# A change to a kernel

A Trainium2 kernel in raw Bass. Each change is traced through the code before it is run; then its result is given, and at the end why.

## The inputs

From the reference program:

~~~python
D_MODEL = 1024
BATCH = 1
SEQ = 512
DEPTH = 1
D_CONV = D_MODEL
CONV_K = 3
HEAD_DIM = 64
N_HEADS = D_MODEL // HEAD_DIM
N_KV_HEADS = 4
GROUP = N_HEADS // N_KV_HEADS
D_ATTN = N_HEADS * HEAD_DIM
D_KV = N_KV_HEADS * HEAD_DIM
WINDOW = 128
BLOCK = 128
ROPE_THETA = 10000.0
D_FF = 2816
N_MOD = 9
EPS = 1e-6
ADA_INIT = 0.5
NEG_INF = -1e30
IN_SPLITS = [D_CONV, D_CONV, D_CONV, D_ATTN, D_KV, D_KV, D_MODEL, D_MODEL]
IN_OFFSETS = [int(o) for o in np.cumsum(IN_SPLITS)[:-1]]
D_IN = int(sum(IN_SPLITS))
MEM_LEN = 256
MIX_WIDTH = D_MODEL
HGRN_WIDTH = MIX_WIDTH // 2
MLSTM_WIDTH = MIX_WIDTH - HGRN_WIDTH
HGRN_HEADS = 4
HGRN_HEAD_DIM = HGRN_WIDTH // HGRN_HEADS
MLSTM_HEADS = 4
MLSTM_HEAD_DIM = MLSTM_WIDTH // MLSTM_HEADS
CONV_WIDTH = 5
XATTN_HEADS = 4
XATTN_HEAD_DIM = D_MODEL // XATTN_HEADS
D_FF_2 = 4 * D_MODEL
CHUNK = 64
NORM_EPS = 1e-6
MLSTM_FGATE_BIAS = 3.0
D_IN_2 = 5 * HGRN_WIDTH + 4 * MLSTM_WIDTH + 4 * MLSTM_HEADS
_drawn_inputs = setup_inputs
def setup_inputs(seed=0):
    out = dict(first_inputs(seed))
    for name, value in second_inputs(seed + 1).items():
        if name != "x":
            out[name + "_2"] = value
    return out
def setup_inputs(seed=0):
    import zlib
    import numpy as np
    out = dict(_drawn_inputs(seed))
    spreads = {}
    factors = {'g_ffn1': 5.853,
     'sinks': 8.0,
     'g_ffn2': 6.203,
     'norm_xattn_2': 8.0,
     'norm_mem_2': 7.83,
     'hgrn_norm_2': 2.776,
     'mlstm_conv_b_2': 8.0,
     'mlstm_norm_2': 3.161,
     'norm_mlp_2': 6.451}
    for name, (base, spread) in spreads.items():
        noise = np.random.default_rng([zlib.crc32(name.encode()), seed]).standard_normal(out[name].shape)
        drawn = base * np.exp(spread * noise) if base else spread * noise
        out[name] = __import__('jax').numpy.asarray(drawn.astype(out[name].dtype))
    for name, factor in factors.items():
        out[name] = (out[name] * factor).astype(out[name].dtype)
    return out
~~~

## The kernel

This version passes the check below. Parts that the changes do not touch are left out, as marked.

~~~python
from contextlib import ExitStack
import numpy as np
import concourse.bass as bass
from concourse import mybir
ALU = mybir.AluOpType
ACT = mybir.ActivationFunctionType
AX_X = mybir.AxisListType.X
F32 = mybir.dt.float32
F32R = mybir.dt.float32r
U8 = mybir.dt.uint8
P = 128
S = 512
D = 1024
DC = D // P
NB = S // P
EPS = 1e-6
# ... lines 17 to 24 left out
NH2 = 4
# ... lines 26 to 29 left out
MLP_PARTS = 4
# ... lines 31 to 33 left out
V_FFN_LEN = 2 * (FF // P) + len(FF_PARTS) * DC
# ... lines 35 to 39 left out
V_FFN = (0, V_WO + DC)
V_GATE = V_FFN[1] + V_FFN_LEN
V_HG = V_GATE + 1
V_ML = V_HG + 5 * NH2
# ... lines 44 to 47 left out
V_XO = V_XQ + DC
V_MLP = V_XO + DC
# ... lines 50 to 52 left out
ADA_PART = (16, 36, 56, 72)
# ... lines 54 to 57 left out
    part = v // 24
    base, k, gu = ADA_HEAD_N + PART_LEN * part, v - 24 * part, 2 * FF_PARTS[part]
    return base + 2 * k if k < gu + ADA_TAIL else base + gu + ADA_TAIL + k
def raw_of_ada(a):
    if a < ADA_HEAD_N:
        return a
    part = sum(a >= start for start in ADA_PART[1:])
    return ADA_HEAD_N + PART_LEN * part + 2 * (a - ADA_PART[part]) + 1
def chunks_of(v):
    return FF_PARTS[2] if any(base + 60 <= v < base + V_FFN_LEN for base in V_FFN) else DC
# ... lines 68 to 74 stand in the diff
        where[name] = at
# ... lines 76 to 80 left out
CON, N_CON = columns(("ident", P), ("ones", P), ("rot", P), ("tri", 2 * P), ("win", 2 * P), ("sel", 8 * P))
SUM, NEG_MAX, SINK, DEN, RDEN, ROW_MAX = range(6)
def build(nc, x_in, mem_in, vec_in, con_in, rope_in, mask_in, w8_in, w6_in, out):
    with ExitStack() as ctx:
        def sb(name, shape, dt=F32):
            return ctx.enter_context(nc.sbuf_tensor(name, shape, dt))
        def sem(name):
            return ctx.enter_context(nc.semaphore(name))
        bank = [ctx.enter_context(nc.psum_tensor(f"bank{i}", [P, S], F32)) for i in range(8)]
# ... lines 90 to 92 left out
        xT = sb("xT", [P, DC, S])
        hhi = sb("hhi", [P, DC, S], F32R)
        hlo = sb("hlo", [P, DC, S], F32R)
# ... lines 96 to 103 left out
        gscale = sb("gscale", [P, 9 * DC])
        cact = sb("cact", [P, DC])
        zero_col = sb("zero_col", [P, 1])
        eps_col = sb("eps_col", [P, 1])
        neg_b_in = sb("neg_b_in", [P, 36])
# ... lines 109 to 114 stand in the diff
        square_sum = sb("square_sum", [P, S])
        rstd = sb("rstd", [P, S])
        normed = [sb(f"normed{i}", [P, S]) for i in range(2)]
        gate_in = [sb(f"gate_in{i}", [P, S]) for i in range(2)]
        opnd = [sb(f"opnd{i}", [P, S]) for i in range(2)]
# ... lines 120 to 142 left out
        hg = [{n: place(S) for n in ("q", "f0", "k0", "f1", "k1", "g", "v")} for _ in range(2)]
        q_fwd = place(S)
        fprod = [place(S) for _ in range(2)]
# ... lines 146 to 151 stand in the diff
        neg_m = [place(S) for _ in range(2)]
# ... lines 153 to 158 left out
        row = {n: place(S) for n in ("ig", "z", "t", "lf", "cum0", "cum1", "a")}
# ... lines 160 to 168 left out
        ones = con[:, CON["ones"]:CON["ones"] + P]
# ... lines 170 to 173 left out
        def vcol(name, i=0, rows=P):
            return vec[0:rows, VEC[name] + i:VEC[name] + i + 1]
# ... lines 176 to 187 left out
        unit_done = sem("unit_done")
        evac = [sem(f"evac{i}") for i in range(2)]
# ... lines 190 to 192 left out
        setup_v = sem("setup_v")
        setup_a = sem("setup_a")
        mods_done = sem("mods_done")
        sq_done, sq_added, sum_done = sem("sq_done"), sem("sq_added"), sem("sum_done")
        rstd_ln, rstd_done = sem("rstd_ln"), sem("rstd_done")
        normed_done, h_hi, h_ready = sem("normed_done"), sem("h_hi"), sem("h_ready")
        op_src, op_hi, op_ready = sem("op_src"), sem("op_hi"), sem("op_ready")
        rot_done, rope_mul, rope_done = sem("rot_done"), sem("rope_mul"), sem("rope_done")
        vT_done, vtok_done = sem("vT_done"), sem("vtok_done")
        conv_step, pad_done = sem("conv_step"), sem("pad_done")
# ... lines 203 to 207 left out
        gate_chain, acol_done = sem("gate_chain"), sem("acol_done")
        sig_done, fk_done = sem("sig_done"), sem("fk_done")
        lev_done, lev_taken, decay, sc_taken = sem("lev_done"), sem("lev_taken"), sem("decay"), sem("sc_taken")
        o2_done, hsq_done, hsum_done, hln_done, hrs_done, hnorm_t = (
            sem("o2_done"), sem("hsq_done"), sem("hsum_done"), sem("hln_done"), sem("hrs_done"), sem("hnorm_t"))
# ... lines 213 to 219 stand in the diff
            if n == N_FFN1:
# ... lines 221 to 228 stand in the diff
        def norm_src(n, c):
# ... lines 230 to 235 stand in the diff
        def view(first, *dims):
            return bass.AP(first.tensor, first.offset, [first.ap[0], *dims])
# ... lines 238 to 251 left out
        def unit_groups():
            out = []
            for h in range(NH2):
                nxt = range(V_HG + 5 * (h + 1), V_HG + 5 * (h + 2)) if h + 1 < NH2 else range(V_ML, V_ML + 5)
                out.append(("hg", h, list(nxt)))
            for h in range(NH2):
# ... lines 258 to 263 stand in the diff
            return view(t[:, (S // 2, 2 * S)[dr]:(S // 2, 2 * S)[dr] + 1], [S, 2], [1, S // 2])
# ... lines 265 to 315 left out
        def _(pool):
            pool.dma_start(xT[:], x_in).then_inc(x_landed, 16)
# ... lines 318 to 324 stand in the diff
                    pool.dma_start(memT, mem_in).then_inc(mem_landed, 16)
                for c in range(1, DC - 1):
                    pool.wait_ge(sq_done, DC * n + c + 1)
                    if c > 1:
# ... lines 329 to 334 stand in the diff
            def split(v, dv=0, u=None, du=0):
# ... lines 336 to 341 left out
            def split_next(v):
                if nxt[0] <= v + 1 < V_END:
                    split(v + 1)
                    nxt[0] = v + 2
            def norm_square(n, c):
                w = width(n)
                x_ready(act, n, c)
                if c == 0 and n > 0:
                    act.wait_ge(sum_done, n)
                if c > 2:
                    act.wait_ge(sq_added, (DC - 2) * n + c - 2)
                dst = square_sum if c == 0 else square[c % 2]
                nc.scalar.activation(dst[:, 0:w], norm_src(n, c), ACT.Square).then_inc(sq_done, 1)
            def norm_stats(n, start=0):
# ... lines 356 to 372 stand in the diff
                                         bias=shift(n, c)).then_inc(h_hi, 1)
            def operand_hi(j, c):
                nc.scalar.activation(ghi[:, c, :], opnd[j % 2][:], ACT.Copy).then_inc(op_hi, 1)
            def evacuate(v, out_ap, func, bias=None, scale=1.0, n=S):
                b = bank[v % 2][:, 0:n]
                if bias is None:
                    nc.scalar.activation(out_ap, b, func, scale=scale).then_inc(evac[v % 2], 1)
                else:
                    nc.scalar.activation(out_ap, b, func, bias=bias, scale=scale).then_inc(evac[v % 2], 1)
            def swiglu(f):
                base, j0 = V_FFN[f], J_FFN[f]
                for part, kc in enumerate(FF_PARTS):
# ... lines 385 to 408 left out
                    body(kc // 2 - 1, True)
# ... lines 410 to 415 stand in the diff
            nc.scalar.activation(cact[:], vec[:, VEC["c"]:VEC["c"] + DC], ACT.Silu).then_inc(cact_ready, 1)
            act.wait_ge(setup_v, 1)
            nc.scalar.activation(lbt[:, 1, :], lbt[:, 0, :], ACT.Exp).then_inc(setup_a, 1)
# ... lines 419 to 502 left out
            for c in range(DC):
                split_next(V_WO + c)
                if c > 0:
                    norm_square(N_FFN2, c - 1)
# ... lines 507 to 528 stand in the diff
                    h = (v - V_HG) // 5
                    act.wait_ge(vT_done, 2 + h + 1)
                    nc.scalar.activation(hg[h % 2]["v"], bank[5][:], ACT.Copy).then_inc(vtok_done, 1)
                elif v >= V_ML and (v - V_ML) % 4 == 2:
                    h = (v - V_ML) // 4
                    act.wait_ge(vT_done, 2 + NH2 + h + 1)
                    nc.scalar.activation(ml[h % 2]["v"], bank[4][:], ACT.Copy).then_inc(vtok_done, 1)
            def group_unit(v):
                if v < V_ML:
# ... lines 538 to 591 stand in the diff
            def take_scores(h, z, dst):
                act.wait_ge(lev_done, ITEMS * h + z + 1)
                src = bank[2 + z % 2][:].rearrange("p (a t) -> p a t", t=S // 2)
# ... lines 595 to 689 left out
# ... lines 690 to 704 stand in the diff
                    v = V_MLP + DC + c
                    if c < DC - 1 or not last:
# ... lines 707 to 718 stand in the diff
# ... lines 719 to 725 left out
            def split_next(v):
                if nxt[0] <= v + 1 < V_END:
                    split(v + 1)
                    nxt[0] = v + 2
            def stt(out_ap, in0, scalar, in1, op0, op1):
                return nc.vector.scalar_tensor_tensor(out=out_ap, in0=in0, scalar=scalar, in1=in1, op0=op0, op1=op1)
            def norm(n):
                w = width(n)
                dve.wait_ge(rstd_done, n + 1)
                def rest(c):
                    dve.wait_ge(h_hi, H_AT[n] + c + 1)
                    hi, lo = h_out(n, c)
                    stt(lo, normed[c % 2][:, 0:w], shift(n, c), hi.bitcast(F32), ALU.add,
                        ALU.subtract).then_inc(h_ready, 1)
                for c in range(DC):
                    if n in H_AT:
                        if c >= 2:
                            rest(c - 2)
                        if H_AT[n] + c >= 2:
                            dve.wait_ge(h_ready, H_AT[n] + max(c - 1, 0))
# ... lines 746 to 756 stand in the diff
                nc.vector.tensor_tensor(lo[:, c, :], opnd[j % 2][:] if src is None else src,
                                        hi[:, c, :].bitcast(F32), ALU.subtract).then_inc(op_ready, 1)
            def residual(v, c, scale=None, dv=0):
                dve.wait_ge(unit_done, v + 1 + 4 * dv)
# ... lines 761 to 783 left out
            def swiglu(f):
                base, j0 = V_FFN[f], J_FFN[f]
                for part, kc in enumerate(FF_PARTS):
# ... lines 787 to 823 left out
# ... lines 824 to 836 stand in the diff
            nc.vector.tensor_tensor(lbt[:, 0, :], lbv, lbv, ALU.subtract).then_inc(setup_v, 1)
            nc.vector.tensor_scalar(neg_b_in[:], vec[:, VEC["b_in"]:VEC["b_in"] + 36], -1.0, None, ALU.mult)
            nc.vector.tensor_scalar(neg_sink[:], vec[:, VEC["sinks"]:VEC["sinks"] + N_Q], -1.0, None,
                                    ALU.mult).then_inc(setup_v, 1)
# ... lines 841 to 843 left out
            nc.vector.tensor_tensor(lbt[:, 0, :], lbt[:, 1, :], lbt[:, 2, :], ALU.mult).then_inc(setup_v, 1)
            dve.wait_ge(setup_v, 4)
            nc.vector.tensor_tensor(lbs[:, 0, :], lbt[:, 0, :], lbt[:, 0, :], ALU.subtract).then_inc(setup_v, 1)
            dve.wait_ge(setup_v, 5)
# ... lines 848 to 853 stand in the diff
            with dve.Fori(1, ADA_HEAD_N // 4) as i:
# ... lines 855 to 1005 left out
            for c in range(DC):
                split_next(V_WO + c)
# ... lines 1008 to 1025 stand in the diff
                dve.wait_ge(gate_chain, chain[0])
            link(stt(R["lf"], R["z"], 0.0, R["t"], ALU.min, ALU.subtract))
            split_next(V_HG)
            for dr in range(2):
                rev = (lambda t: t) if dr == 0 else (lambda t: t[:, ::-1])
                a_row = R["a"] if dr == 0 else R["z"]
                if dr == 1:
                    split_next(V_HG + 1)
                link(nc.vector.tensor_tensor_scan(rev(R[f"cum{dr}"]), rev(R["lf"]), rev(R["lf"]), 0.0, ALU.add, ALU.bypass))
                link(nc.vector.tensor_tensor(a_row, R["ig"], R[f"cum{dr}"], ALU.subtract))
# ... lines 1036 to 1054 stand in the diff
                n, blk = S >> (m + 1), 1 << m
# ... lines 1056 to 1065 left out
            def hg_item(h, z):
# ... lines 1067 to 1081 left out
                dve.wait_ge(decay, EVENTS * h + 3 + m)
# ... lines 1083 to 1099 stand in the diff
                            nc.vector.tensor_tensor(q_fwd, s["q"], s["f0"], ALU.mult).then_inc(decay, 1)
                        hg_item(h, 2 * sl)
                        split_next(v)
                        if sl == 1 and h > 0:
                            operand_lo(J_Y2 + h - 1, h - 1)
                        if sl < 4:
# ... lines 1106 to 1119 stand in the diff
                        dve.wait_ge(op_ready, J_Y2 + NH2)
                    for tap in range(5):
                        w = vcol("mconv_w", DC * tap + 4 * k + h)
                        src = s[t][:, tap:tap + S]
                        if tap == 0:
                            ins = nc.vector.tensor_scalar(dmat[k], src, w, None, ALU.mult)
                        else:
                            dve.wait_ge(tap_done, 10 * h + 5 * k + tap)
                            ins = stt(dmat[k], src, w, dmat[k], ALU.mult, ALU.add)
                        ins.then_inc(tap_done, 1)
# ... lines 1130 to 1137 stand in the diff
                    if y >= 2:
# ... lines 1139 to 1148 left out
                for y in range(2 * NB):
# ... lines 1150 to 1157 left out
                    dve.wait_ge(s_mul, 8 * h + y + 1)
# ... lines 1159 to 1165 stand in the diff
                    ins.then_inc(ml_step, 1)
# ... lines 1167 to 1193 left out
            for c in range(DC + 4):
# ... lines 1195 to 1200 left out
                if c >= 5 and c % 2 == 1:
                    x_output((c - 5) // 2)
                    for e in range(2):
                        dve.wait_ge(pv_out, 16 + (c - 5) // 2 + 1)
# ... lines 1205 to 1219 stand in the diff
                for c in range(DC):
                    v = V_MLP + DC + c
# ... lines 1222 to 1228 stand in the diff
        @block.tensor
        def _(pe):
            def unit(v, src, dv=0, n=S, first=None, rows=None):
                kc = chunks_of(v)
                hi, lo = src
                pe.wait_ge(w_split, v + 1 + 4 * dv)
                if v >= 2 or not isinstance(dv, int):
                    pe.wait_ge(evac[v % 2], v // 2 + 2 * dv)
                wh, wl = whi[v % 2], wlo[v % 2]
                outs = ((bank[v % 2], 0),) if rows is None else rows
                for dst, off in outs:
                    m = P if rows is None else 8
                    for c in range(kc):
                        if first is not None:
                            pe.wait_ge(first[0], first[1] + c + 1)
                        ws = slice(c * P + off, c * P + off + m)
                        nc.tensor.matmul(dst[0:m, 0:n], wh[:, ws], hi[:, c, :], start=c == 0, stop=False)
                        nc.tensor.matmul(dst[0:m, 0:n], wh[:, ws], lo[:, c, :], start=False, stop=False)
                        ins = nc.tensor.matmul(dst[0:m, 0:n], wl[:, ws], hi[:, c, :], start=False, stop=c == kc - 1)
                ins.then_inc(unit_done, 1)
            def unit_part(v, src, c0, c1):
                hi, lo = src
                if c0 == 0:
                    pe.wait_ge(w_split, v + 1)
                    pe.wait_ge(evac[v % 2], v // 2)
                wh, wl, dst = whi[v % 2], wlo[v % 2], bank[v % 2]
                for c in range(c0, c1):
                    ws = slice(c * P, (c + 1) * P)
                    nc.tensor.matmul(dst[:], wh[:, ws], hi[:, c, :], start=c == 0, stop=False)
                    nc.tensor.matmul(dst[:], wh[:, ws], lo[:, c, :], start=False, stop=False)
                    ins = nc.tensor.matmul(dst[:], wl[:, ws], hi[:, c, :], start=False, stop=c == DC - 1)
                if c1 == DC:
                    ins.then_inc(unit_done, 1)
            H, G, M = (hhi, hlo), (ghi, glo), (mem_hi, mem_lo)
            def ada(a, da=0):
                pe.wait_ge(ada_step, DC * (a + 1) + DC * da)
                col = slice(a + da, a + da + 1) if isinstance(da, int) else bass.ds(a + da, 1)
# ... lines 1266 to 1276 stand in the diff
                for part, kc in enumerate(FF_PARTS):
                    v0, j1, a0 = base + 24 * part, j0 + 8 * part, ADA_PART[part]
# ... lines 1279 to 1372 left out
            for c in range(2 * DC):
                unit(V_AP + c, H if c % 2 == 0 else G, first=(op_ready, J_O) if c == 1 else None)
            for c in range(DC):
# ... lines 1376 to 1401 stand in the diff
                    ins = nc.tensor.matmul(bank[3][:, at_:at_ + 8],
                                           row["a" if dr == 0 else "z"][0:8, b * P:(b + 1) * P],
# ... lines 1404 to 1455 left out
            def head_sum(h):
# ... lines 1457 to 1459 left out
                nc.tensor.matmul(bank[4][:], ones, square[0][:], start=True, stop=True).then_inc(hsum_done, 1)
            for kind, h, units in unit_groups():
                units = list(units)
# ... lines 1463 to 1472 stand in the diff
# ... lines 1473 to 1537 left out
            for c in range(DC + 4):
# ... lines 1539 to 1554 left out
                if c >= 4 and c % 2 == 0:
# ... lines 1556 to 1561 left out
                                                   x_probT[:, kb, :], start=kb == 0, stop=kb == 1)
# ... lines 1563 to 1577 stand in the diff
# ... lines 1578 to 1608 left out
    return np.stack(units, axis=1).reshape(-1, *units[0].shape[1:])
# ... lines 1610 to 1621 left out
    for part, (gu, down) in enumerate(swiglu(a["w1_gu"][0], a["w1_down"][0])):
# ... lines 1623 to 1645 left out
    for part in range(MLP_PARTS):
# ... lines 1647 to 1654 left out
    b_in = a["b_in_2"][0]
# ... lines 1656 to 1677 left out
~~~

## The check

Each version is built for the chip and then run in the instruction-level simulator with its race detector on. The run must end, and the outputs must be finite and agree with the reference within bounds. A version can fail by a data race, a semaphore race, a deadlock, NaN or inf, wrong values, a read of memory that it has not written, or a refusal by the build. The simulator fills memory that was never written with NaN and refuses most reads of bytes that still belong to an earlier tile.

## Change 1, to the kernel above

~~~diff
--- before.py
+++ after.py
@@ -68,7 +68,8 @@
 J_FFN = (0, 46)
 J_Y, J_O, J_M = 22, 30, 38
 J_Y2, J_XO, J_MLP = 68, 76, 84
-N_FFN1, N_MIX, N_FFN2, N_FINAL, N_MIX2, N_MEM, N_XATTN, N_MLP, N_OUT = range(9)
+N_FFN1, N_MIX, N_FFN2, N_FINAL, N_MEM, N_XATTN, N_MLP, N_OUT, N_MIX2 = range(9)
+GAIN = {N_FFN1: 0, N_MIX: 1, N_FFN2: 2, N_FINAL: 3, N_MIX2: 4, N_MEM: 5, N_XATTN: 6, N_MLP: 7, N_OUT: 8}
 def columns(*names):
     at, where = 0, {}
     for name, n in names:
@@ -109,6 +110,8 @@
         lbs = sb("lbs", [P, 2, 8])
         lbt = sb("lbt", [P, 3, 8])
         neg_sink = sb("neg_sink", [P, N_Q])
+        fin_mix = sb("fin_mix", [P, 2, DC])
+        eps2_col = sb("eps2_col", [P, 1])
         stat = sb("stat", [P, 2, 6, 4])
         acol = sb("acol", [P, 2, NB, 8])
         square = [sb(f"square{i}", [P, S]) for i in range(2)]
@@ -146,6 +149,7 @@
         scT = place(NB * (S + P))
         ml = [{"q": place(S + 4), "k": place(S + 4), "v": place(S), "o": place(S)} for _ in range(2)]
         gate_rows = place(S)
+        fsq_sum, fsq = q_fwd, fprod
         assert at[0] <= WORK
         at[0] = 0
         ml_q, ml_k = place(S), place(S)
@@ -213,7 +217,9 @@
         tap_done, qk_done, bc_done, bc_out = sem("tap_done"), sem("qk_done"), sem("bc_done"), sem("bc_out")
         pair_done, d_arg, d_exp, s_mul, s_done = sem("pair_done"), sem("d_arg"), sem("d_exp"), sem("s_mul"), sem("s_done")
         nd_done, abs_done, ml_step = sem("nd_done"), sem("abs_done"), sem("ml_step")
-        relu_done = sem("relu_done")
+        fsq_done, fsq_added, fsum_done, fr_ln, fr_done = (
+            sem("fsq_done"), sem("fsq_added"), sem("fsum_done"), sem("fr_ln"), sem("fr_done"))
+        unit_in = sem("unit_in")
         out_v, stored = sem("out_v"), sem("stored")
         block = ctx.enter_context(nc.Block())
         def x_ready(eng, n, c):
@@ -221,8 +227,6 @@
                 return eng.wait_ge(x_landed, 16)
             if n == N_MEM:
                 return eng.wait_ge(mem_landed, 16)
-            if n == N_MIX2:
-                return eng.wait_ge(normed_done, DC * N_FINAL + c + 1)
             v = {N_MIX: V_MIX - DC, N_FFN2: V_WO, N_FINAL: V_GATE - DC, N_XATTN: V_WO2, N_MLP: V_XO,
                  N_OUT: V_END - DC}[n] + c
             eng.wait_ge(evac[v % 2], v // 2 + 1)
@@ -230,6 +234,9 @@
             return memT[:, c, :] if n == N_MEM else xT[:, c, :]
         def width(n):
             return MEM if n == N_MEM else S
+        NORMED_AT = {N_FFN1: 0, N_MIX: 8, N_FFN2: 16, N_FINAL: 24, N_MEM: 32, N_XATTN: 40, N_MLP: 48, N_OUT: 48}
+        def gain_col(n, c):
+            return gscale[:, GAIN[n] * DC + c:GAIN[n] * DC + c + 1]
         H_AT = {N_FFN1: 0, N_MIX: 8, N_FFN2: 16, N_MIX2: 24, N_MEM: 32, N_XATTN: 40, N_MLP: 48}
         def h_out(n, c):
             return (mem_hi[:, c, :], mem_lo[:, c, :]) if n == N_MEM else (hhi[:, c, :], hlo[:, c, :])
@@ -258,6 +265,14 @@
                 first = V_ML + max(5, 4 * (h + 1))
                 out.append(("ml", h, list(range(first, V_ML + 4 * (h + 2))) if h + 1 < NH2 else []))
             return out
+        def unit_dst(v):
+            if v < V_ML:
+                h, k = divmod(v - V_HG, 5)
+                s = hg[h % 2]
+                return (s["q"], s["f0"], s["f1"], gate_in[0][:], s["g"])[k]
+            h, k = divmod(v - V_ML, 4)
+            s = ml[h % 2]
+            return (s["q"][:, 2:2 + S], s["k"][:, 2:2 + S], gate_in[0][:], s["o"])[k]
         def neighbours(t):
             return view(t[:, P:P + 1], [S - P, 2], [2 * S + 2 * P, 2], [1, P])
         def halves(t, dr):
@@ -318,7 +333,7 @@
             pool.dma_start(con[:], con_in).then_inc(con_landed, 16)
             pool.dma_start(rope, rope_in).then_inc(rope_in_s, 16)
             pool.dma_start(mask_f32, mask_in).then_inc(mask_landed, 16)
-            for n in range(9):
+            for n in range(N_OUT + 1):
                 w = width(n)
                 if n == N_MEM:
                     pool.wait_ge(op_ready, J_Y2 + DC)
@@ -329,6 +344,11 @@
                         pool.wait_ge(sq_added, (DC - 2) * n + c - 1)
                     nc.gpsimd.tensor_tensor(square_sum[:, 0:w], square_sum[:, 0:w], square[c % 2][:, 0:w],
                                             ALU.add).then_inc(sq_added, 1)
+                    if n == N_FINAL:
+                        pool.wait_ge(fsq_done, c + 1)
+                        if c > 1:
+                            pool.wait_ge(fsq_added, c - 1)
+                        nc.gpsimd.tensor_tensor(fsq_sum, fsq_sum, fsq[c % 2], ALU.add).then_inc(fsq_added, 1)
         @block.scalar
         def _(act):
             nxt = [0]
@@ -356,17 +376,26 @@
                 w = width(n)
                 for c in range(start, DC):
                     norm_square(n, c)
+                stats(n)
+            def stats(n):
+                w = width(n)
+                nc.scalar.preload_act_table_set("natural_log_exp_and_others")
                 act.wait_ge(sum_done, n + 1)
                 if n > 0:
-                    act.wait_ge(normed_done, DC * n)
+                    act.wait_ge(normed_done, NORMED_AT[n])
                 nc.scalar.activation(rstd[:, 0:w], bank[4][:, 0:w], ACT.Ln, bias=eps_col[:, 0:1],
                                      scale=1.0 / D).then_inc(rstd_ln, 1)
                 act.wait_ge(rstd_ln, n + 1)
                 nc.scalar.activation(rstd[:, 0:w], rstd[:, 0:w], ACT.Exp, scale=-0.5).then_inc(rstd_done, 1)
+            def scaled_hi(n, c):
+                x_ready(act, n, c)
+                scale = fin_mix[:, 0, c:c + 1] if n == N_FINAL else gain_col(n, c)
+                nc.scalar.activation(hhi[:, c, :], xT[:, c, :], ACT.Identity, bias=zero_col[:, 0:1],
+                                     scale=scale).then_inc(h_hi, 1)
             def norm_hi(n, free=None):
                 w = width(n)
                 for c in range(DC):
-                    act.wait_ge(normed_done, DC * n + c + 1)
+                    act.wait_ge(normed_done, NORMED_AT[n] + c + 1)
                     if free is not None and c == 0:
                         act.wait_ge(unit_done, free)
                     nc.scalar.activation(h_out(n, c)[0], normed[c % 2][:, 0:w], ACT.Identity,
@@ -410,6 +439,8 @@
                     for c in range(DC):
                         split(v0 + 2 * kc + c + 1)
                         if part == 2 and c > 0:
+                            if f == 1:
+                                scaled_hi(N_FINAL, c - 1)
                             norm_square((N_MIX, N_FINAL)[f], c - 1)
                 nxt[0] = base + V_FFN_LEN + 1
             act.wait_ge(small_in, 16)
@@ -507,22 +538,32 @@
             norm_stats(N_FFN2, DC - 1)
             norm_hi(N_FFN2)
             swiglu(1)
-            norm_stats(N_FINAL, DC - 1)
-            norm_stats(N_MIX2)
-            norm_hi(N_MIX2)
+            scaled_hi(N_FINAL, DC - 1)
+            norm_square(N_FINAL, DC - 1)
             split_next(V_GATE)
+            nc.scalar.preload_act_table_set("natural_log_exp_and_others")
+            act.wait_ge(fsum_done, 1)
+            nc.scalar.activation(rstd[:], bank[4][:], ACT.Ln, bias=eps2_col[:, 0:1], scale=1.0 / D).then_inc(fr_ln, 1)
+            act.wait_ge(fr_ln, 1)
+            nc.scalar.activation(rstd[:], rstd[:], ACT.Exp, scale=-0.5).then_inc(fr_done, 1)
+            act.wait_ge(sum_done, N_FINAL + 1)
+            nc.scalar.activation(square_sum[:], bank[5][:], ACT.Ln, bias=eps_col[:, 0:1],
+                                 scale=1.0 / D).then_inc(rstd_ln, 1)
+            act.wait_ge(rstd_ln, N_FINAL + 1)
+            nc.scalar.activation(square_sum[:], square_sum[:], ACT.Exp, scale=-0.5).then_inc(rstd_done, 1)
+            split_next(V_HG)
             def b_in(i):
                 return vcol("b_in", i)
-            act.wait_ge(unit_done, V_GATE + 1)
-            nc.scalar.activation(row["ig"][0:8, :], bank[V_GATE % 2][0:8, :], ACT.Identity,
-                                 bias=vcol("b_gate", 0, 8)).then_inc(evac[V_GATE % 2], 1)
-            nc.scalar.activation(row["z"][0:8, :], bank[2][0:8, :], ACT.Identity,
+            act.wait_ge(evac[V_GATE % 2], V_GATE // 2 + 1)
+            nc.scalar.activation(row["z"][0:8, :], row["z"][0:8, :], ACT.Identity,
                                  bias=vcol("b_gate", 1, 8)).then_inc(gate_chain, 1)
+            nc.scalar.activation(row["ig"][0:8, :], row["ig"][0:8, :], ACT.Identity,
+                                 bias=vcol("b_gate", 0, 8)).then_inc(gate_chain, 1)
             act.wait_ge(gate_chain, 1)
             nc.scalar.activation(row["t"][0:8, :], row["z"][0:8, :], ACT.Abs).then_inc(gate_chain, 1)
-            act.wait_ge(gate_chain, 2)
+            act.wait_ge(gate_chain, 3)
             nc.scalar.activation(row["t"][0:8, :], row["t"][0:8, :], ACT.Exp, scale=-1.0).then_inc(gate_chain, 1)
-            act.wait_ge(gate_chain, 3)
+            act.wait_ge(gate_chain, 4)
             nc.scalar.activation(row["t"][0:8, :], row["t"][0:8, :], ACT.Ln, bias=1.0).then_inc(gate_chain, 1)
             def group_values(v):
                 if V_HG <= v < V_ML and (v - V_HG) % 5 == 3:
@@ -538,54 +579,39 @@
                     h, k = divmod(v - V_HG, 5)
                     s = hg[h % 2]
                     col = (0, 4, 8, 12, 16)[k] + h
-                    act.wait_ge(unit_done, v + 1)
-                    if h == 1 and k == 0:
-                        act.wait_ge(acol_done, 1)
-                    if k == 0:
-                        evacuate(v, s["q"], ACT.Silu, bias=b_in(col))
-                    elif k in (1, 2):
+                    act.wait_ge(evac[v % 2], v // 2 + 1)
+                    if k in (1, 2):
                         f, kk, bnd = s[f"f{k - 1}"], s[f"k{k - 1}"], 4 * (k - 1) + h
-                        nc.scalar.activation(f, bank[v % 2][:], ACT.Sigmoid, bias=b_in(col)).then_inc(sig_done, 1)
-                        evacuate(v, kk, ACT.Sigmoid, bias=neg_b_in[:, col:col + 1], scale=-1.0)
-                        act.wait_ge(sig_done, 2 * h + k)
-                        nc.scalar.activation(f, f, ACT.Identity, bias=lbs[:, 0, bnd:bnd + 1],
-                                             scale=lbs[:, 1, bnd:bnd + 1]).then_inc(fk_done, 1)
-                        act.wait_ge(evac[v % 2], v // 2 + 1)
+                        nc.scalar.activation(kk, f, ACT.Sigmoid, bias=neg_b_in[:, col:col + 1],
+                                             scale=-1.0).then_inc(sig_done, 1)
+                        nc.scalar.activation(f, f, ACT.Sigmoid, bias=b_in(col)).then_inc(sig_done, 1)
+                        act.wait_ge(sig_done, 4 * h + 2 * k - 1)
                         nc.scalar.activation(kk, kk, ACT.Identity, bias=zero_col[:, 0:1],
                                              scale=lbs[:, 1, bnd:bnd + 1]).then_inc(fk_done, 1)
-                    elif k == 3:
-                        if h > 0:
-                            act.wait_ge(vT_done, 2 + h)
-                        evacuate(v, gate_in[0][:], ACT.Identity, bias=b_in(col))
+                        act.wait_ge(sig_done, 4 * h + 2 * k)
+                        nc.scalar.activation(f, f, ACT.Identity, bias=lbs[:, 0, bnd:bnd + 1],
+                                             scale=lbs[:, 1, bnd:bnd + 1]).then_inc(unit_in, 1)
                     else:
-                        evacuate(v, s["g"], ACT.Silu, bias=b_in(col))
+                        dst, func = unit_dst(v), ACT.Identity if k == 3 else ACT.Silu
+                        nc.scalar.activation(dst, dst, func, bias=b_in(col)).then_inc(unit_in, 1)
                 else:
                     h, k = divmod(v - V_ML, 4)
-                    s = ml[h % 2]
                     col = 20 + 4 * k + h
-                    act.wait_ge(unit_done, v + 1)
-                    if h == 0 and k == 0:
-                        act.wait_ge(pad_done, 4)
-                    if h >= 2 and k == 0:
-                        act.wait_ge(op_ready, J_Y2 + 4 + h - 1)
-                    if k < 2:
-                        evacuate(v, s["qk"[k]][:, 2:2 + S], ACT.Identity, bias=b_in(col))
-                    elif k == 2:
-                        act.wait_ge(vT_done, 2 + NH2 + h)
-                        evacuate(v, gate_in[0][:], ACT.Identity, bias=b_in(col))
-                    else:
-                        evacuate(v, s["o"], ACT.Sigmoid, bias=b_in(col))
+                    act.wait_ge(evac[v % 2], v // 2 + 1)
+                    dst, func = unit_dst(v), ACT.Sigmoid if k == 3 else ACT.Identity
+                    nc.scalar.activation(dst, dst, func, bias=b_in(col)).then_inc(unit_in, 1)
             def ml_unit(v):
                 split_next(v)
                 group_unit(v)
-                group_values(v)
+                group_values(v - 1)
             def head_square(src):
                 nc.scalar.activation(square[0][:], src, ACT.Square).then_inc(hsq_done, 1)
             def head_rstd(h):
                 act.wait_ge(hsum_done, h + 1)
-                nc.scalar.activation(rstd[:], bank[4][:], ACT.Ln, bias=eps_col[:, 0:1], scale=1.0 / P).then_inc(hln_done, 1)
+                nc.scalar.activation(square[1][:], bank[4][:], ACT.Ln, bias=eps_col[:, 0:1],
+                                     scale=1.0 / P).then_inc(hln_done, 1)
                 act.wait_ge(hln_done, h + 1)
-                nc.scalar.activation(rstd[:], rstd[:], ACT.Exp, scale=-0.5).then_inc(hrs_done, 1)
+                nc.scalar.activation(square[1][:], square[1][:], ACT.Exp, scale=-0.5).then_inc(hrs_done, 1)
             def head_hi(h):
                 act.wait_ge(op_src, h + 1)
                 nc.scalar.activation(ghi[:, h, :], opnd[h % 2][:], ACT.Copy).then_inc(op_hi, 1)
@@ -690,15 +716,19 @@
             for c in range(DC):
                 split_next(V_XO + c)
                 if c > 0:
+                    scaled_hi(N_MLP, c - 1)
                     norm_square(N_MLP, c - 1)
-            norm_stats(N_MLP, DC - 1)
-            norm_hi(N_MLP)
+            scaled_hi(N_MLP, DC - 1)
+            norm_square(N_MLP, DC - 1)
             def mlp(i, last):
                 for c in range(DC):
                     v = V_MLP + c
                     split(v + 1, 4 * i, raw_of(v + 1), 4 * i)
-                    act.wait_ge(unit_done, v + 1 + 16 * i)
-                    nc.scalar.activation(gate_in[c % 2][:], bank[v % 2][:], ACT.Relu).then_inc(evac[v % 2], 1)
+                    if c == 0 and isinstance(i, int) and i == 0:
+                        stats(N_MLP)
+                    act.wait_ge(evac[v % 2], v // 2 + 1 + 8 * i)
+                    act.wait_ge(op_ready, J_MLP + c - 1 + DC * i)
+                    nc.scalar.activation(opnd[c % 2][:], gate_in[c % 2][:], ACT.Square).then_inc(op_src, 1)
                     act.wait_ge(op_src, 8 + c + 1 + DC * i)
                     nc.scalar.activation(ghi[:, c, :], opnd[c % 2][:], ACT.Copy).then_inc(op_hi, 1)
                 for c in range(DC):
@@ -707,12 +737,13 @@
                         split(v + 1, 4 * i, raw_of(v + 1), 4 * i)
                     if last and c > 0:
                         norm_square(N_OUT, c - 1)
-            with act.Fori(0, MLP_PARTS - 1) as i:
+            mlp(0, False)
+            with act.Fori(1, MLP_PARTS - 1) as i:
                 mlp(i, False)
             mlp(MLP_PARTS - 1, True)
             norm_stats(N_OUT, DC - 1)
             for c in range(DC):
-                act.wait_ge(normed_done, DC * N_OUT + c + 1)
+                act.wait_ge(normed_done, NORMED_AT[N_OUT] + c + 1)
                 act.dma_start(out[:, c, :], xT[:, c, :]).then_inc(stored, 16)
         @block.vector
         def _(dve):
@@ -746,11 +777,15 @@
                         dst = normed[c % 2][:, 0:w]
                     else:
                         dst = xT[:, c, :]
-                    stt(dst, norm_src(n, c), gscale[:, n * DC + c:n * DC + c + 1], rstd[:, 0:w], ALU.mult,
-                        ALU.mult).then_inc(normed_done, 1)
+                    stt(dst, norm_src(n, c), gain_col(n, c), rstd[:, 0:w], ALU.mult, ALU.mult).then_inc(normed_done, 1)
                 if n in H_AT:
                     rest(DC - 2)
                     rest(DC - 1)
+            def scaled_lo(n, c):
+                scale = fin_mix[:, 0, c:c + 1] if n == N_FINAL else gain_col(n, c)
+                dve.wait_ge(h_hi, H_AT[N_MIX2 if n == N_FINAL else n] + c + 1)
+                stt(hlo[:, c, :], xT[:, c, :], scale, hhi[:, c, :].bitcast(F32), ALU.mult,
+                    ALU.subtract).then_inc(h_ready, 1)
             def operand_lo(j, c, src=None, bufs=None):
                 hi, lo = bufs or (ghi, glo)
                 dve.wait_ge(op_hi, j + 1)
@@ -824,13 +859,21 @@
                     v = v0 + 2 * kc
                     for c in range(DC):
                         split(v + c + 1)
+                        if f == 1 and part == 2 and c > 0:
+                            scaled_lo(N_FINAL, c - 1)
                         residual(v + c, c, mod(2 if f == 0 else 8, c))
+                        if f == 1 and part == 2:
+                            dve.wait_ge(evac[(v + c) % 2], (v + c) // 2 + 1)
+                            if c > 2:
+                                dve.wait_ge(fsq_added, c - 2)
+                            stt(fsq_sum if c == 0 else fsq[c % 2], xT[:, c, :], fin_mix[:, 1, c:c + 1], xT[:, c, :],
+                                ALU.mult, ALU.mult).then_inc(fsq_done, 1)
                         if f == 0 and c < ADA_TAIL:
                             ada(ADA_PART[part + 1] - ADA_TAIL + c)
                     if f == 0:
                         take_mods(max(3 * DC, ADA_PART[part]), ADA_PART[part + 1])
                 nxt[0] = base + V_FFN_LEN + 1
-            for t, val in ((zero_col, 0.0), (eps_col, EPS)):
+            for t, val in ((zero_col, 0.0), (eps_col, EPS), (eps2_col, EPS * EPS)):
                 nc.vector.memset(t[:], val)
             dve.wait_ge(small_in, 16)
             lbv = vec[:, VEC["lb"]:VEC["lb"] + 8]
@@ -848,6 +891,11 @@
             nc.vector.tensor_scalar(lbs[:, 1, :], lbs[:, 0, :], -1.0, 1.0, ALU.mult, ALU.add).then_inc(setup_v, 1)
             gain = vec[:, VEC["gain"]:VEC["gain"] + 9 * DC]
             nc.vector.tensor_copy(gscale[:], gain).then_inc(mods_done, 1)
+            g_fin, g_mix2 = (gain[:, GAIN[n] * DC:(GAIN[n] + 1) * DC] for n in (N_FINAL, N_MIX2))
+            nc.vector.tensor_tensor(fin_mix[:, 0, :], g_fin, g_mix2, ALU.mult)
+            nc.vector.tensor_tensor(fin_mix[:, 1, :], g_fin, g_fin, ALU.mult).then_inc(setup_v, 1)
+            dve.wait_ge(setup_v, 7)
+            nc.vector.tensor_scalar(fin_mix[:, 1, :], fin_mix[:, 1, :], EPS, None, ALU.add).then_inc(setup_v, 1)
             dve.wait_ge(cact_ready, 1)
             for a in range(4):
                 ada(a)
@@ -1008,18 +1056,20 @@
                 residual(V_WO + c, c, mod(5, c))
             norm(N_FFN2)
             swiglu(1)
-            norm(N_FINAL)
-            norm(N_MIX2)
+            scaled_lo(N_FINAL, DC - 1)
             split_next(V_GATE)
             for dr in range(2):
                 for t in "qk":
                     for cols in (slice(0, 2), slice(S + 2, S + 4)):
                         ins = nc.vector.memset(ml[dr][t][:, cols], 0.0)
             ins.then_inc(pad_done, 1)
-            dve.wait_ge(gate_chain, 4)
-            dve.wait_ge(evac[V_GATE % 2], V_GATE // 2 + 1)
             R = {k: t[0:8, :] for k, t in row.items()}
-            chain = [4]
+            dve.wait_ge(unit_done, V_GATE + 1)
+            dve.wait_ge(fr_done, 1)
+            nc.vector.tensor_tensor(R["z"], bank[2][0:8, :], rstd[0:8, :], ALU.mult)
+            nc.vector.tensor_tensor(R["ig"], bank[V_GATE % 2][0:8, :], rstd[0:8, :], ALU.mult).then_inc(evac[V_GATE % 2], 1)
+            dve.wait_ge(gate_chain, 5)
+            chain = [5]
             def link(ins):
                 chain[0] += 1
                 ins.then_inc(gate_chain, 1)
@@ -1036,19 +1086,28 @@
                 link(nc.vector.tensor_tensor_scan(rev(R["t"]), rev(a_row), rev(a_row), 0.0, ALU.max, ALU.max))
                 nc.vector.tensor_scalar(gate_rows[32 * dr:32 * dr + 8, :], R["t"], -1.0, None, ALU.mult)
                 link(stt(gate_rows[64 + 32 * dr:72 + 32 * dr, :], R["t"], -1.0, R[f"cum{dr}"], ALU.mult, ALU.subtract))
+            def unit_evac(v):
+                dve.wait_ge(unit_done, v + 1)
+                if v < V_ML and (v - V_HG) % 5 == 3 and v > V_HG + 5:
+                    dve.wait_ge(vT_done, 2 + (v - V_HG) // 5)
+                if v >= V_ML and (v - V_ML) % 4 == 2:
+                    dve.wait_ge(vT_done, 2 + NH2 + (v - V_ML) // 4)
+                nc.vector.tensor_tensor(unit_dst(v), bank[v % 2][:], rstd[:], ALU.mult).then_inc(evac[v % 2], 1)
+            def x_final(c):
+                dve.wait_ge(rstd_done, N_FINAL + 1)
+                stt(xT[:, c, :], xT[:, c, :], gain_col(N_FINAL, c), square_sum[:], ALU.mult,
+                    ALU.mult).then_inc(normed_done, 1)
             def head_out(h, src, gname, gate):
                 dve.wait_ge(hrs_done, h + 1)
-                stt(normed[0][:], src, vcol(gname, h % NH2), rstd[:], ALU.mult, ALU.mult).then_inc(hnorm_t, 1)
+                stt(normed[0][:], src, vcol(gname, h % NH2), square[1][:], ALU.mult, ALU.mult).then_inc(hnorm_t, 1)
                 dve.wait_ge(hnorm_t, h + 1)
                 nc.vector.tensor_tensor(opnd[h % 2][:], normed[0][:], gate, ALU.mult).then_inc(op_src, 1)
             def hg_out(h):
-                vg = V_HG + 5 * h + 4
-                dve.wait_ge(evac[vg % 2], vg // 2 + 1)
+                dve.wait_ge(unit_in, 5 * h + 5)
                 dve.wait_ge(o2_done, h + 1)
                 head_out(h, bank[6][:], "hgrn_g", hg[h % 2]["g"])
             def ml_out(h):
-                vo = V_ML + 4 * h + 3
-                dve.wait_ge(evac[vo % 2], vo // 2 + 1)
+                dve.wait_ge(unit_in, 5 * NH2 + 4 * h + 4)
                 head_out(NH2 + h, ml_h[0], "mlstm_g", ml[h % 2]["o"])
             def update(s, m):
                 f0, f1 = fsrc(s, 0, m), fsrc(s, 1, m)
@@ -1083,17 +1142,19 @@
                 update(s, m)
             for k in range(5):
                 split_next(V_HG + k)
+                unit_evac(V_HG + k)
+                for c in range(2 * k, min(2 * k + 2, DC)):
+                    x_final(c)
             dve.wait_ge(acol_done, 1)
             nc.vector.tensor_copy(acol[:].rearrange("p a b c -> p (a b c)"), bank[3][:, 0:64]).then_inc(acol_done, 1)
             for kind, h, units in unit_groups():
                 units = list(units)
                 if kind == "hg":
                     s = hg[h % 2]
-                    vq = V_HG + 5 * h
                     for sl, v in enumerate(units):
                         if sl == 0:
-                            dve.wait_ge(evac[vq % 2], vq // 2 + 1)
-                            dve.wait_ge(fk_done, 4 * h + 4)
+                            dve.wait_ge(fk_done, 2 * h + 2)
+                            dve.wait_ge(unit_in, 5 * h + 3)
                             nc.vector.tensor_tensor(normed[1][:], s["k0"], s["k1"], ALU.add).then_inc(decay, 1)
                             if h > 0:
                                 dve.wait_ge(lev_done, ITEMS * h)
@@ -1106,14 +1167,14 @@
                             hg_item(h, 2 * sl + 1)
                         if sl == 0 and h > 0:
                             hg_out(h - 1)
+                        unit_evac(v)
                     if h == NH2 - 1:
                         hg_out(h)
                         operand_lo(J_Y2 + h, h)
                     continue
                 s = ml[h % 2]
                 for k, t in enumerate("qk"):
-                    v = V_ML + 4 * h + k
-                    dve.wait_ge(evac[v % 2], v // 2 + 1)
+                    dve.wait_ge(unit_in, 5 * NH2 + 4 * h + k + 1)
                     if h > 0:
                         dve.wait_ge(abs_done, 2 * h)
                     else:
@@ -1130,8 +1191,12 @@
                 if h > 0:
                     ml_out(h - 1)
                     operand_lo(J_Y2 + NH2 + h - 1, NH2 + h - 1)
+                def ml_unit():
+                    v = units.pop(0)
+                    split_next(v)
+                    unit_evac(v)
                 if units:
-                    split_next(units.pop(0))
+                    ml_unit()
                 def arg(y):
                     b, dr = divmod(y, 2)
                     t0, t1, _ = s_range(dr, b)
@@ -1159,7 +1224,7 @@
                     d = at_ + b * P - t0
                     nc.vector.tensor_tensor(sT[dr][:, d:d + P], sT[dr][:, d:d + P], tri[:, dr, :], ALU.mult).then_inc(s_done, 1)
                     if y > 1 and y % 2 == 1 and units:
-                        split_next(units.pop(0))
+                        ml_unit()
                 n_ = [ML_STEPS * h]
                 def step(ins):
                     n_[0] += 1
@@ -1205,15 +1270,19 @@
                         operand_lo(J_XO + c - 5 + e, c - 5 + e, src=xq[:, c - 5 + e, :])
             for c in range(DC):
                 split_next(V_XO + c)
+                if c > 0:
+                    scaled_lo(N_MLP, c - 1)
                 residual(V_XO + c, c)
-            norm(N_MLP)
+            scaled_lo(N_MLP, DC - 1)
             def mlp(i, last):
                 for c in range(DC):
                     v = V_MLP + c
                     split(v + 1, 4 * i)
-                    dve.wait_ge(evac[v % 2], v // 2 + 1 + 8 * i)
-                    dve.wait_ge(op_ready, J_MLP + c - 1 + DC * i)
-                    nc.vector.tensor_tensor(opnd[c % 2][:], gate_in[c % 2][:], gate_in[c % 2][:], ALU.mult).then_inc(op_src, 1)
+                    dve.wait_ge(unit_done, v + 1 + 16 * i)
+                    dve.wait_ge(op_src, 8 + c - 1 + DC * i)
+                    if c == 0 and isinstance(i, int) and i == 0:
+                        dve.wait_ge(rstd_done, N_MLP + 1)
+                    stt(gate_in[c % 2][:], bank[v % 2][:], 0.0, rstd[:], ALU.max, ALU.mult).then_inc(evac[v % 2], 1)
                     dve.wait_ge(op_hi, J_MLP + c + 1 + DC * i)
                     nc.vector.tensor_tensor(glo[:, c, :], opnd[c % 2][:], ghi[:, c, :].bitcast(F32),
                                             ALU.subtract).then_inc(op_ready, 1)
@@ -1222,7 +1291,8 @@
                     if c < DC - 1 or not last:
                         split(v + 1, 4 * i)
                     residual(v, c, dv=4 * i)
-            with dve.Fori(0, MLP_PARTS - 1) as i:
+            mlp(0, False)
+            with dve.Fori(1, MLP_PARTS - 1) as i:
                 mlp(i, False)
             mlp(MLP_PARTS - 1, True)
             norm(N_OUT)
@@ -1266,11 +1336,11 @@
                 nc.tensor.matmul(bank[7][:, col], ada_acc[a % 4], ones[:, 0:1], start=True,
                                  stop=True).then_inc(ada_done, 1)
             def norm_sum(n):
-                w = width(n)
+                b = bank[5 if n == N_FINAL else 4][:, 0:width(n)]
                 pe.wait_ge(sq_added, (DC - 2) * (n + 1))
-                nc.tensor.matmul(bank[4][:, 0:w], ones, square_sum[:, 0:w], start=True, stop=False)
+                nc.tensor.matmul(b, ones, square_sum[:, 0:width(n)], start=True, stop=False)
                 pe.wait_ge(sq_done, DC * (n + 1))
-                nc.tensor.matmul(bank[4][:, 0:w], ones, square[1][:, 0:w], start=False, stop=True).then_inc(sum_done, 1)
+                nc.tensor.matmul(b, ones, square[1][:, 0:width(n)], start=False, stop=True).then_inc(sum_done, 1)
             def swiglu(f):
                 base, j0 = V_FFN[f], J_FFN[f]
                 n = (N_FFN1, N_FFN2)[f]
@@ -1376,26 +1446,29 @@
                 unit(V_WO + c, H, first=(op_ready, J_M) if c == 0 else None)
             norm_sum(N_FFN2)
             swiglu(1)
+            unit(V_GATE, H, first=(h_ready, H_AT[N_MIX2]), rows=((bank[V_GATE % 2], 0), (bank[2], 8)))
+            pe.wait_ge(fsq_added, DC - 2)
+            nc.tensor.matmul(bank[4][:], ones, fsq_sum, start=True, stop=False)
+            pe.wait_ge(fsq_done, DC)
+            nc.tensor.matmul(bank[4][:], ones, fsq[1], start=False, stop=True).then_inc(fsum_done, 1)
             norm_sum(N_FINAL)
-            norm_sum(N_MIX2)
-            unit(V_GATE, H, first=(h_ready, H_AT[N_MIX2]), rows=((bank[V_GATE % 2], 0), (bank[2], 8)))
             def group_turn(v):
                 if V_HG <= v < V_ML and (v - V_HG) % 5 == 3:
-                    pe.wait_ge(evac[v % 2], v // 2 + 1)
+                    pe.wait_ge(unit_in, v - V_HG + 1)
                     if v > V_HG + 5:
                         pe.wait_ge(vtok_done, 2 + (v - V_HG) // 5)
                     turn_values(gate_in[0], bank[5], NB)
                 elif v >= V_ML and (v - V_ML) % 4 == 2:
-                    pe.wait_ge(evac[v % 2], v // 2 + 1)
+                    pe.wait_ge(unit_in, v - V_HG + 1)
                     turn_values(gate_in[0], bank[4], NB)
             def group_unit(v):
                 unit(v, H)
-                group_turn(v)
+                group_turn(v - 1)
             for k in range(5):
-                unit_part(V_HG + k, H, 0, 2)
+                unit_part(V_HG + k, H, 0, 4)
                 group_turn(V_HG + k - 1)
-                unit_part(V_HG + k, H, 2, DC)
-            pe.wait_ge(gate_chain, 13)
+                unit_part(V_HG + k, H, 4, DC)
+            pe.wait_ge(gate_chain, 14)
             for dr in range(2):
                 for b in range(NB):
                     at_ = (dr * NB + b) * 8
@@ -1463,10 +1536,10 @@
                 if kind == "hg":
                     for sl, v in enumerate(units):
                         unit_part(v, H, 0, 2)
-                        group_turn(v - 1)
                         if sl == 0 and h > 0:
                             hg_values(h - 1)
                         hg_item(h, 2 * sl)
+                        group_turn(v - 1)
                         unit_part(v, H, 2, 6)
                         if sl == 0 and h > 0:
                             head_sum(h - 1)
@@ -1563,15 +1636,19 @@
                     ins.then_inc(pv_done, 1)
             for c in range(DC):
                 unit(V_XO + c, G, first=(op_ready, J_XO) if c == 0 else None)
-            norm_sum(N_MLP)
-            def mlp(i, first):
+            def mlp(i):
                 for c in range(DC):
-                    unit(V_MLP + c, H, 4 * i, first=first if c == 0 else None)
+                    unit(V_MLP + c, H, 4 * i)
                 for c in range(DC):
                     unit(V_MLP + DC + c, G, 4 * i, first=(op_ready, J_MLP + DC * i) if c == 0 else None)
-            mlp(0, (h_ready, H_AT[N_MLP]))
+            unit(V_MLP, H, first=(h_ready, H_AT[N_MLP]))
+            norm_sum(N_MLP)
+            for c in range(1, DC):
+                unit(V_MLP + c, H)
+            for c in range(DC):
+                unit(V_MLP + DC + c, G, first=(op_ready, J_MLP) if c == 0 else None)
             with pe.Fori(1, MLP_PARTS) as i:
-                mlp(i, None)
+                mlp(i)
             norm_sum(N_OUT)
 def constants():
     con = np.zeros((P, N_CON), np.float32)
~~~

### Trace

1. Hunks in order.
- N_* is renumbered, with a GAIN map. `fin_mix` and `eps2_col` are added, and `fsq_sum, fsq` alias `q_fwd, fprod`.
- New semaphores are fsq_*, fsum_done, fr_* and unit_in; relu_done goes.
- x_ready, NORMED_AT, gain_col and unit_dst are set up. Pool runs 8 norms plus the fsq adds.
- ACT gets stats, scaled_hi, a new gate prologue, in-place bias and function for the units, and head rstd in `square[1]`. Its MLP squares.
- DVE gets scaled_lo, fsq, fin_mix set-up, gate evacuation, unit_evac and x_final, and evacuates the MLP.
- PE puts N_FINAL in bank 5 and fsum in bank 4, takes the gate unit first and moves group_turn. MLP part 0 is peeled on all three engines.

2. Is the folded algebra right? The product of the two norms is 1/sqrt(mean(g²x²) + EPS·(mean x² + EPS)), which is 1/sqrt(mean((g²+EPS)x²) + EPS²). `fin_mix[:, 1]` is g²+EPS and eps2_col is EPS·EPS. The operand is x·g_fin·g_mix2. rstd varies along the free (token) dimension, so scaling after the matmul and before the bias is exact. In the MLP, max(z,0)·rstd squared equals the old relu squared.

3. Counts by norm. MEM, XATTN, MLP, OUT are 4 to 7; sq_done goes by 8 and sq_added by 6, in that order. rstd_done for N_FINAL is 4. x_final makes 8 normed_done increments, 24 to 32, from k=0..3; MEM waits from 32, XATTN from 40. MLP makes none, so 48 serves both MLP and OUT. h_ready: MIX2 24 to 32 through scaled_lo, MEM to 40, XATTN to 48, MLP to 56. They agree.

4. fsq. c=0 writes fsq_sum and c=1 fsq[1]. Pool at c=1 waits fsq_done 2. DVE at c=3 rewrites fsq[1] after fsq_added 1, and at c=7 after 5, which covers Pool's c=5 read. Pool ends at 6, and PE waits DC-2 = 6 and then fsq_done 8. Can it cycle? DVE at c needs Pool c-2, which needs ACT's square c-2. That needs the evac of down unit c-2, already given by DVE.

5. hhi is rewritten during the last part's down units: does PE still read H? scaled_hi(c-1) first waits for the evac of down unit c-1, and that unit follows every gate/up unit in PE order. PE matmuls complete in program order, so H is free. hlo follows through h_hi. For N_MLP the V_XO units read G, and the evac again orders the writes.

6. fin_mix set-up: the unchanged code raises setup_v to 6 (the wait at 5 precedes the lbs[:,1] increment). Products make 7, `dve.wait_ge(setup_v, 7)` covers the in-place add, and that makes 8. Readers come much later, behind DVE increments.

7. Gate prologue. PE's V_GATE needs h_ready 25..32, produced without the sum. ACT then gets fsum_done, and DVE needs fr_done before evacuating; no cycle. ACT overwrites rstd: N_FFN2's readers ended before norm_hi finished, since it waited on every normed_done. square_sum is overwritten after `sum_done, N_FINAL + 1`, past PE's read. z and ig are DVE writes, and the evac increment sits on the later one. gate_chain: z 1, ig 2, Abs 3, Exp 4, Ln 5; DVE starts at 5. lf gives 6 and each direction adds 4, so the end is 14, PE's wait.

8. Banks. Bank 5 is read by ACT's Ln, and turn_values writes it after unit_in 4, later on ACT. Bank 4's fsum is read before fr_done. Bank 2 is read by DVE before gate_chain can move, and PE's level work comes after 14. unit_evac has one PSUM input, which is legal for VectorE.

9. x_final rewrites xT. ACT's last reads are its N_FINAL squares, before rstd_done 4. square_sum is next written by norm_square(N_MEM,0), behind mem_landed, itself behind op_ready J_Y2+DC and therefore after x_final.

10. Units. unit_in rises once per unit, so PE's `v - V_HG + 1` is exact, DVE's `5*h+3` covers f0 and f1, and the ml form 20+4h+k+1 is exact. sig_done adds two for k=1 and two for k=2: waits 4h+1 and 4h+2, then 4h+3 and 4h+4. fk_done adds one each, wait 2h+2. kk reads f before f is changed in place.

11. Removed waits. acol_done before head 1: the writer is now DVE, which waits acol_done 1 before all groups. pad_done: DVE writes both pads and interiors, and ACT works after evac. op_ready for ml heads 2 and 3: DVE's ml_unit follows ml_out(h-1) and its operand_lo. gate_in[0]: V_HG+8 waits vT_done 3, V_ML+2 waits 6, the old values. hg q for the next head is written after hg_out(h-1), and unit_done(v) follows hg_values(h-1).

12. Turn delay. hg k=3 is turned during k=4. In ml h=0, unit 6 is turned with 7, and in h=1, 10 with 11; ACT's group_values(v-1) matches. DVE calls ml_unit once and again at y=3,5,7, four slots for at most four units.

13. Can ACT's new wait on evac cycle with DVE? In hg slot 0 DVE needs hrs_done before unit_evac(v). This closes only if ACT calls head_rstd before group_unit. In ml, ACT's ml_unit must lie after what DVE's step y needs. Those call sites are left out; printed lines show no cycle.

14. rstd must survive until the last unit_evac: head_rstd now uses square[1], and head_out reads it there. PE's N_FINAL read of square[1] precedes that. Other users in left-out lines cannot be checked.

15. MLP. DVE's gate_in write waits op_src 8+c-1+8i: for c=2 that is 9, square 0 done; for i=1, c=0 it is 15, square 6 done. ACT's opnd write waits op_ready J_MLP+c-1+8i, lo of c-2. ghi reuse: the evac of V_MLP in part i+1 follows PE's G reads of part i. In part 0, PE finishes V_MLP and then norm_sum; ACT splits V_MLP+1 before stats, and DVE evacuates after rstd_done. No cycle. Fori 1..2 plus peeled 0 and 3 cover four parts on ACT and DVE; PE covers 0 and 1..3.

16. `preload_act_table_set` is not described by the Trainium skill; its builder behaviour is unseen. The added tiles are 64 and 4 bytes per partition.

17. No printed line gives a fault. The riskiest change is moving evacuation to DVE with ACT behind it; unit_in and evac close its data side, and the residual risk is a deadlock through unseen call order. A pass is the forecast.

Verdict before the run: it passes the check (chance of passing: 77 in 100).

### Result

The version deadlocked.

~~~text
DeadlockException: Deadlock detected!
simulate(): machine quiescent with 12 timeline(s) still parked — deadlock:
  Core 0: DVE waits for ACT, ACT waits for DVE.
  The program has branches, so an instruction said to be still to come may never run.
  Core 0: DVE is stuck at I-6450 (TensorTensor, kernel.py:755): w_hi (Sem110) is 215 and must be >= 216. ACT I-2298 (Activation, kernel.py:361) would add 1, but comes 2 instructions after I-2295, where ACT is stuck; 121 more instructions would add to it.
  Core 0: ACT is stuck at I-2295 (Activation, kernel.py:596): evac1 (Sem114) is 106 and must be >= 107. DVE I-6461 (TensorTensor, kernel.py:1095) would add 1, but comes 7 instructions after I-6450, where DVE is stuck; 61 more instructions would add to it.
  Core 0: SP is stuck at I-17028 (FusedRegOps, just before kernel.py:285): w_split (Sem111) is 215 and must be >= 216. DVE I-
~~~

## Trying a fix

DVE's w_hi wait for 216 is the split of unit 215; ACT's evac1 wait for 107 is unit 213 (213 // 2 + 1). The constants give V_GATE = 212 and V_HG = 213. In the gate chain's `dr == 1` pass DVE calls `split_next(V_HG + 1)`, which needs ACT's high half of V_HG + 2. ACT's prologue splits only to V_HG + 1, then `group_unit(V_HG)` waits for evac. The change moved that increment from ACT to DVE's `unit_evac(V_HG)`, behind the gate chain, so each waits for the other. DVE must evacuate V_HG before asking for V_HG + 2. Its five-unit loop already repeats `split_next(V_HG + 1)` at k = 1, after that evacuation, so the early call can go. An earlier ACT split would touch ACT's order. Later printed loops ask only one unit ahead after evacuating the previous one.

~~~diff
--- before.py
+++ after.py
@@ -1080,6 +1080,4 @@
                 rev = (lambda t: t) if dr == 0 else (lambda t: t[:, ::-1])
                 a_row = R["a"] if dr == 0 else R["z"]
-                if dr == 1:
-                    split_next(V_HG + 1)
                 link(nc.vector.tensor_tensor_scan(rev(R[f"cum{dr}"]), rev(R["lf"]), rev(R["lf"]), 0.0, ALU.add, ALU.bypass))
                 link(nc.vector.tensor_tensor(a_row, R["ig"], R[f"cum{dr}"], ALU.subtract))
~~~

The chain now reaches its end on DVE alone, V_HG is evacuated, ACT proceeds to split V_HG + 2, and the k = 1 call finds it. PE needs neither that split nor the chain's two `dr` passes for V_HG and V_HG + 1. Split order and all counts stay the same because of `nxt`. The main risk is a second cycle in the hg slots, where left-out ACT calls such as `head_rstd` must precede `group_unit`, or a late rstd reader that this stop hid. Chance of passing: 72 in 100.

The patched version passed the check.

The run confirms the cycle and the early call's removal as its cure; the patched version was not run on a chip. DVE's part of the split of V_HG + 2 now follows the gate chain in its order. "The constants give V_GATE = 212" rests on the left-out V_WO; the printed support is the message, whose waits for units 213 and 215 fit V_HG = 213. That `group_unit(V_HG)` follows ACT's prologue directly is also a left-out call. No other printed place needs mending.

## Why change 1 failed

The rule comes from the code and the message: a wait placed ahead of an increment closes a cycle when the partner must have that increment before it can satisfy the wait. Before the change, ACT waited only on `unit_done, v + 1` and made the evac increment itself, so DVE's early split could wait for ACT without holding ACT up. A chip should hang too (not run); the Trainium skill's page "Debugging Trainium Hangs" lists unsatisfiable semaphore waits as a cause.

The trace in hindsight. Step 13 asked the right question, "Can ACT's new wait on evac cycle with DVE?", but tried only the head groups and the mLSTM steps. Step 7 walked the gate chain and counted `gate_chain` to 14 without listing the split calls inside it, so the first unit was never traced.

The printed code shows the danger. DVE issues `split_next(V_HG)` and `split_next(V_HG + 1)` before any `unit_evac`, while ACT's new prologue stops at `split_next(V_HG)`. ACT's call for the first five units is not printed, but the message gives its order: I-2298, which would raise `w_hi` to 216, comes after I-2295, where ACT is stuck on `evac1`.

"Printed lines show no cycle" was therefore too strong, and so was step 17's "No printed line gives a fault", on which the forecast of a pass rested. The patched version passes with the counts of step 7 unchanged.

To carry over. When evacuation of a unit moves to another engine, list for both engines the order of each look-ahead split and each evacuation, starting with the first unit and including splits interleaved in earlier code. The engine that now evacuates unit v must not first wait for a split which its partner issues only after that evacuation.
